# A change to a kernel

A Trainium2 kernel in raw Bass for eight cores. Each change is traced through the code before it is run; then its result is given, and at the end why.

## The inputs

From the reference program:

~~~python
D_MODEL = 1024
BATCH = 1
SEQ = 512
DEPTH = 1
PLE_DIM = 256
D_CONV = 512
CONV_A_WIDTH = 3
N_HEADS = 4
HEAD_K = 128
HEAD_V = 128
D_DN_K = N_HEADS * HEAD_K
D_DN_V = N_HEADS * HEAD_V
CONV_DN_WIDTH = 3
CHUNK = 64
D_FF = 4 * D_MODEL
EPS = 1e-6
SPLITS = (D_CONV, D_CONV, D_CONV, 2 * D_DN_K + D_DN_V, D_DN_V,
          N_HEADS, N_HEADS, N_HEADS, N_HEADS, D_MODEL, D_MODEL)
D_IN_PROJ = sum(SPLITS)
kernel_name = "hybrid_gated_conv_deltanet_encoder_block"
_drawn_inputs = setup_inputs
def setup_inputs(seed: int = 0) -> dict:
    key = jax.random.key(seed)
    ks = jax.random.split(key, 24)
    L = DEPTH
    f32 = jnp.float32
    def dense(k, fan_in, fan_out):
        return jax.random.normal(k, (L, fan_in, fan_out), f32) * fan_in ** -0.5
    def gain(k, n):
        return 1.0 + 0.02 * jax.random.normal(k, (L, n), f32)
    a_log_f = jnp.log(jax.random.uniform(ks[5], (L, N_HEADS), f32, 1.0, 16.0))
    a_log_b = jnp.log(jax.random.uniform(ks[6], (L, N_HEADS), f32, 1.0, 16.0))
    def dt_bias(k):
        u = jax.random.uniform(k, (L, N_HEADS), f32)
        dt = jnp.exp(u * (jnp.log(0.1) - jnp.log(0.001)) + jnp.log(0.001))
        return dt + jnp.log(-jnp.expm1(-dt))
    return {
        "x": jax.random.normal(ks[0], (BATCH, SEQ, D_MODEL), f32),
        "p": jax.random.normal(ks[1], (DEPTH, BATCH, SEQ, PLE_DIM), f32),
        "g_mix": gain(ks[2], D_MODEL),
        "w_in": dense(ks[3], D_MODEL, D_IN_PROJ),
        "conv_a": jax.random.normal(ks[4], (L, CONV_A_WIDTH, D_CONV), f32) * CONV_A_WIDTH ** -0.5,
        "conv_qkv": jax.random.normal(ks[7], (L, CONV_DN_WIDTH, 2 * D_DN_K + D_DN_V), f32) * CONV_DN_WIDTH ** -0.5,
        "a_log_f": a_log_f,
        "a_log_b": a_log_b,
        "dt_bias_f": dt_bias(ks[8]),
        "dt_bias_b": dt_bias(ks[9]),
        "g_dn_norm": gain(ks[10], HEAD_V),
        "w_a_out": dense(ks[11], D_CONV, D_MODEL),
        "w_dn_out": dense(ks[12], D_DN_V, D_MODEL),
        "w_o": dense(ks[13], D_MODEL, D_MODEL),
        "g_ffn": gain(ks[14], D_MODEL),
        "w_ff1": dense(ks[15], D_MODEL, D_FF),
        "w_ff2": dense(ks[16], D_FF, D_MODEL),
        "g_ple": gain(ks[17], D_MODEL),
        "w_ple_gate": dense(ks[18], D_MODEL, D_MODEL),
        "w_ple_proj": dense(ks[19], PLE_DIM, D_MODEL),
        "g_final": 1.0 + 0.02 * jax.random.normal(ks[20], (D_MODEL,), f32),
    }
def setup_inputs(seed=0):
    import zlib
    import numpy as np
    out = dict(_drawn_inputs(seed))
    spreads = {}
    factors = {'g_mix': 2.929,
     'a_log_f': 24.317,
     'g_dn_norm': 35.199,
     'g_ffn': 13.674,
     'g_ple': 200.0,
     'g_final': 25.949,
     'dt_bias_f': 51.32,
     'w_ple_gate': 24.48,
     'p': 8.0,
     'w_ple_proj': 8.0}
    for name, (base, spread) in spreads.items():
        noise = np.random.default_rng([zlib.crc32(name.encode()), seed]).standard_normal(out[name].shape)
        drawn = base * np.exp(spread * noise) if base else spread * noise
        out[name] = __import__('jax').numpy.asarray(drawn.astype(out[name].dtype))
    for name, factor in factors.items():
        out[name] = (out[name] * factor).astype(out[name].dtype)
    return out
~~~

## The kernel

This version passes the check below. Parts that the changes do not touch are left out, as marked.

~~~python
from contextlib import ExitStack
import numpy as np
import concourse.bass as bass
from concourse import mybir
ALU = mybir.AluOpType
ACT = mybir.ActivationFunctionType
F32 = mybir.dt.float32
F32R = mybir.dt.float32r
P = 128
N_CORES = 8
SEQ = 512
D = 1024
KD = D // P
H = 4
C = 64
CW = C + 2
CH = SEQ // C
XC = CH * CW
# ... lines 19 to 24 left out
DIRS = 2
D_FF = 4 * D
EPS = 1e-6
OWN = slice(C, P)
# ... lines 29 to 34 left out
SLAB = 2048
PW = 512
KS = SLAB // PW
KV_SLABS = 4
KV_TILES = 2 * KV_SLABS
# ... lines 40 to 63 left out
C_GMIX, C_GFFN, C_GPLE, C_GFIN = 0, 8, 16, 24
# ... lines 65 to 76 left out
M_ID = 0
# ... lines 78 to 135 left out
def make_schedule():
# ... lines 137 to 164 left out
    last = [("kv", H + 3, k) for k in range(KD)]
# ... lines 166 to 168 left out
    is_unit = lambda st: st[0] in ("kv", "unit", "halo")
# ... lines 170 to 181 left out
    upto(("kv", H, KD - 1))
    s += [("key_factors",), ("key_roots",), ("make_k", 0), ("make_k", 1)]
    upto(("kv_norm", H))
    s += [("split", H + 2), ("seed",), ("level", 1), ("first_inverse",), *(("kv", H + 1, k) for k in range(KD)),
          ("kv_norm", H + 1), *(("kv", H + 2, k) for k in range(KD)), ("split", H + 3)]
# ... lines 187 to 200 left out
    upto(("tokens", KV_TILES - 1))
# ... lines 202 to 221 left out
    s += rest
    s += [*job_units(pg)[:5], ("row_norm", 1), *job_units(pg)[5:], ("evac", pg)]
    return s + [("final",)]
# ... lines 225 to 230 stand in the diff
for _n, _step in enumerate(SCHEDULE):
    if _step[0] in ("unit", "halo"):
        _mms = (unit_matmuls if _step[0] == "unit" else halo_matmuls)(*_step[1:])
        for _i, _at in enumerate(_mms):
            LAST_USE[AT_SLAB[_at][0]] = _n, _i, _step, len(_mms)
            if AT_SLAB[_at][0] not in LOADS:
                LOADS.append(AT_SLAB[_at][0])
ENDS_AT = {}
for _s, (_n, _i, _step, _len) in sorted(LAST_USE.items(), key=lambda item: item[1][:2]):
    _j = _step[1]
    if _i == _len - 1 and not any(st[0] == _step[0] and st[1] == _j for st in SCHEDULE[_n + 1:]):
        SLAB_END[_s] = "job", _j
    else:
        SLAB_END[_s] = "used", _ended
# ... lines 245 to 251 stand in the diff
for _s in LOADS:
    _at = min(FREE_FROM)
    FREE_FROM.remove(_at)
    _, SLOT[_s], FREED_BY[_s] = _at
    USE[_s] = sum(SLOT[_o] == SLOT[_s] for _o in SLOT) - 1
    _last = LAST_USE[_s][0] if _s >= KV_SLABS else \
        SCHEDULE.index(("split", 2 * _s + 1) if _s else ("first_split", 1, 1))
    FREE_FROM.append((_last, SLOT[_s], _s))
def encoder_block(nc, x_in, x_own, p_own, stream, cols_in, masks_in, out):
    with ExitStack() as ctx:
        def sb(name, shape, dt=F32, stack=ctx):
            return stack.enter_context(nc.sbuf_tensor(name, shape, dt))
        def sem(name):
            return ctx.enter_context(nc.semaphore(name))
        ring_a = sb("ring_a", [P, SLOTS_A, SLAB])
# ... lines 267 to 269 left out
        ones = sb("ones", [P, P])
        n_own = sb("n_own", [P, KD, CW])
        p_t = sb("p_t", [P, 2, C])
        h_t = sb("h_t", [P, KD, C])
        h_tok = sb("h_tok", [P, PW])
# ... lines 275 to 281 left out
        beta = sb("beta", [P, NB, DIRS * H])
# ... lines 283 to 298 left out
        ring_c = sb("ring_c", [P, 2, SLAB])
        yx = sb("yx", [P, 2, GROUPS, GB, H, C])
        y, ax = yx[:, 0], yx[:, 1]
        a_wide = sb("a_wide", [P, SLAB])
        z_wide = sb("z_wide", [P, SLAB])
        own_decay = sb("own_decay", [P, H, C])
        first = ExitStack()
        xn = sb("xn", [P, KD, XC], F32, first)
        n_hi = sb("n_hi", [P, KD, XC], F32R, first)
        n_lo = sb("n_lo", [P, KD, XC], F32R, first)
        kv_hi = sb("kv_hi", [P, 2, SLAB // 2], F32R, first)
        kv_lo = sb("kv_lo", [P, 2, SLAB // 2], F32R, first)
        sq_x = sb("sq_x", [P, 1 + SQ_BUFS, XC], F32, first)
        rs = sb("rs", [P, 2, XC], F32, first)
        first.close()
        ring_b = sb("ring_b", [P, SLOTS_B, SLAB])
# ... lines 315 to 320 left out
        mixed = sb("mixed", [P, KD, C])
        sig = sb("sig", [P, 2, H, C])
        sig_d = sb("sig_d", [P, KD, C])
        ple = sb("ple", [P, KD, C])
# ... lines 325 to 327 left out
        q_sb = mixed[:].rearrange("p k n -> p (k n)")[:, 0:H * CW].rearrange("p (i n) -> p i n", n=CW)
        c_sb = ple[:, 0:H]
        halo_t = sig_d[:].rearrange("p k n -> p (k n)")[:, 0:KD * HALO_M].rearrange("p (k n) -> p k n", n=HALO_M)
# ... lines 331 to 358 left out
        o_acc, w_end, state = (by_head(k_lin, i) for i in (0, 1, 3))
        states = (state, w_end)
        o_junk = w_end
        merged, hg, out_sb = (k_lin[:, i * PW:(i + 1) * PW].rearrange("p (k n) -> p k n", n=C) for i in range(3))
# ... lines 363 to 369 stand in the diff
        extra = ctx.enter_context(nc.psum_tensor("extra", [P, 4, PW], F32))
        ident = masks[:, M_ID:M_ID + P]
        incl, strict, halves = (
            [masks[:, at + d * P:at + (d + 1) * P] for d in range(2)] for at in (M_INCL, M_STRICT, M_HALF))
        fold = masks[:, M_FOLD:M_FOLD + C]
        inc64 = [masks[:, M_INC64 + d * C:M_INC64 + (d + 1) * C] for d in range(DIRS)]
        off = [masks[:, M_OFF + l * C:M_OFF + (l + 1) * C] for l in range(LEVELS)]
        dirs = masks[:, M_DIR:M_DIR + NB * C].rearrange("p (b n) -> p b n", b=NB)
        in_half = [off[GROW][:, (1 - h) * Q:(1 - h) * Q + 1] for h in range(2)]
        x_in_s = [sem(f"x_landed{i}") for i in range(4)]
# ... lines 380 to 385 stand in the diff
        nown_s, nhi_s, nlo_s, w16_s, spread_s, kvn_s, head_s = (sem(n) for n in (
            "own_norm_made", "input_hi_made", "input_lo_made", "small_weights_scaled", "rstd_copied", "kv_normed",
            "head0_landed"))
# ... lines 389 to 396 stand in the diff
        kk_s, gap_s, gev_s, join_s, x_s, xt_s, tri_s = (by_group(n) for n in (
            "kk_done", "gap_done", "gap_copied", "x_joined", "x_made", "x_turned", "xt_widened"))
        ident32_s, seed_s, n_s, krun_s = (sem(n) for n in (
            "ident32_made", "seed_made", "level_made", "decayed_keys_made"))
        gx_s = by_group("gates_spread")
        scol_s, trix_s, ownx_s = sem("scan_columns_made"), sem("scan_inverse"), sem("own_inverse")
        maps_s, wmap_s, umap_s, link_s, smap_s = (sem(n) for n in (
            "maps_done", "w_map_made", "u_map_made", "links_done", "step_map_made"))
        step_s, sta_s, std_s, kept_s = (sem(n) for n in (
            "step_done", "state_made_by_scalar", "state_made_by_vector", "state_kept"))
        qkp_s, qkd_s, oqk_s = sem("own_qk_done"), sem("own_qk_decayed"), sem("own_qk_masked")
        rows_s, orow_s, oqp_s, oq_s, oin_s, oc_s, odiag_s = (sem(n) for n in (
            "own_rows_done", "own_rows_made", "own_q_done", "own_q_made", "own_o_done", "own_o_copied",
            "own_rstd_diagonal"))
        osq_s, omean_s, oroot_s, orstd_s, oturn_s, yd_s = (sem(n) for n in (
            "o_squared", "o_mean", "o_root", "o_rstd", "o_turned", "y_dn_made"))
        used_s, job_s, evac_s, turned_s = (sem(n) for n in (
            "slab_used", "job_done", "job_copied", "job_turned"))
        halo_s, qin_s, bxin_s, bx_s, ya_s, hres_s = (sem(n) for n in (
            "halo_made", "q_in", "bx_in", "bx_made", "ya_made", "residual_added"))
        fin_s = [sem(f"turned_read{i}") for i in range(2)]
        qtap_s, qs_s, qsq_s, gated_s, dmul_s, hadd_s, hg_s, hsq_s = (sem(n) for n in (
            "q_convolved", "q_silu", "q_squared", "a_gated", "merged", "ple_added", "residual_scaled",
            "residual_squared"))
        relu_s = sem("relu_made")
        htok_s, xturn_s, xtok_s, psig_s, fdiag_s, fturn_s = (sem(n) for n in (
            "token_residual_added", "x_own_turned", "x_own_copied", "ple_gate_made",
            "final_diagonal", "final_turned"))
        rsum_s, rvar_s, rroot_s, rrstd_s = (sem(n) for n in ("row_summed", "row_variance", "row_root", "row_rstd"))
        fsum_s, fvar_s, froot_s, done_s = (sem(n) for n in ("final_summed", "final_variance", "final_root",
                                                            "out_made"))
        dv_s, pl_s = sem("vector_steps"), sem("pool_steps")
        gate_x = (y, ax)
        def slab(s):
            r = SLOT[s]
            if r < SLOTS_A:
                return ring_a[:, r]
            if r < SLOTS_A + SLOTS_B:
                return ring_b[:, r - SLOTS_A]
            return late_slots[r - SLOTS_A - SLOTS_B]
        def wait_slab(eng, s):
            eng.wait_ge(slab_s[SLOT[s]], 16 * (USE[s] + 1))
        def residual_job(j):
            return JOBS[j][0][0] in ("wo", "f2")
        def wait_read(eng, j):
            if residual_job(j):
                eng.wait_ge(hres_s, 2 * sum(residual_job(i) for i in range(j + 1)))
            else:
                n = TURNS.index(j)
# ... lines 446 to 448 left out
        def tokens_of(j):
            return tok_sb[:, TURNS.index(j) % 2, :]
        def columns(t, c):
            return t[:, c * (PW // 2):(c + 1) * (PW // 2)]
        def kv_weights(i):
            return slab(i // 2).rearrange("p (k n) -> p k n", k=KD)[:, :, (i % 2) * P:(i % 2 + 1) * P]
# ... lines 455 to 459 left out
        def by_depth(t, i):
            return t[:, i % 2, :].rearrange("p (k n) -> p k n", k=KD)
        def depths(h):
            return slice(h * H, (h + 1) * H)
        def kv_psum(i):
            return dense[:, 2 * (i % 2):2 * (i % 2) + 2, 0:XC // 2]
# ... lines 466 to 478 left out
        def spread_over(m):
            return m.unsqueeze(1).unsqueeze(1).broadcast_to([P, GB, H, C])
# ... lines 481 to 484 left out
        def quarter(t):
            return slice(t * Q, (t + 1) * Q)
        def level_masked(eng, l):
            return eng.tensor_tensor(n_wide[l % 2], a_sets, off[l].unsqueeze(1).broadcast_to([P, SH, C]), ALU.mult)
        def small_cols(at, n):
            return cols[:, at:at + n]
        def over(col, n):
            return col.unsqueeze(len(col.shape)).broadcast_to([*col.shape, n])
        def over_group(m, p=slice(0, P), n=GH):
            return m[p].unsqueeze(1).broadcast_to([p.stop - p.start, n, C])
# ... lines 495 to 498 left out
        def half(e):
            return slice(e * C, (e + 1) * C)
        def heads_of(t):
            return t.rearrange("p (h n) -> p h n", h=H)
        def turned(j):
            return dense[:, 2 + TURNS.index(j) % 2, :]
        def turned_pair(j):
            return turned(j).rearrange("p (i e n) -> p i e n", i=H, e=2)
        def by_block(t):
            return t.rearrange("p (e i) n -> p i e n", e=2)
        def tiles(a, i):
            return a[:, i * H:(i + 1) * H, :]
        block = ctx.enter_context(nc.Block())
        @block.sync
# ... lines 513 to 519 stand in the diff
                elif by == "maps":
                    sp.wait_ge(maps_s, NB + 1)
                elif by == "scan":
                    sp.wait_ge(step_s, 5)
                elif by is not None and by < KV_SLABS:
                    for i in (2 * by, 2 * by + 1):
                        wait_split(sp, i)
# ... lines 527 to 533 stand in the diff
            for i in range(4):
                sp.dma_start(xn[:, 2 * i:2 * i + 2, :], x_in[:, 2 * i:2 * i + 2, :]).then_inc(x_in_s[i], 16)
                if i == 0:
                    sp.dma_start(first, from_first).then_inc(head_s, 16)
                elif i == 1:
                    sp.dma_start(second, from_second).then_inc(slab_s[SLOT[0]], 16)
            sp.dma_start(masks[:, 0:P], masks_in[:, 0:P]).then_inc(ident_s, 16)
            load(1)
            sp.dma_start(masks[:, P:], masks_in[:, P:N_KEPT]).then_inc(masks_in_s, 16)
            sp.dma_start(h_t[:], x_own).then_inc(own_in_s, 16)
            sp.dma_start(p_t[:], p_own).then_inc(p_in_s, 16)
            for s in LOADS[2:SLOTS_A]:
                load(s)
            for s in LOADS[SLOTS_A:]:
                load(s)
            for i in range(2):
                sp.wait_ge(done_s, i + 1)
                sp.dma_start(tiles(out, i), tiles(out_sb, i)).then_inc(out_s, 16)
            sp.wait_ge(out_s, 2 * 16)
        @block.tensor
        def _(pe):
            mm = nc.tensor.matmul
            def sums():
                pe.wait_ge(ones_s, 1)
                pe.wait_ge(ssq_s, KD - 1)
                for c in range(CH):
                    mm(extra[0:CW, 1, c:c + 1], sq_x[:, 0, c * CW:(c + 1) * CW], ones[:, 0:1], start=True, stop=True)
                for c in range(CH):
                    b, e = divmod(c, 2)
                    last = mm(extra[half(e), 1, CH + b:CH + b + 1], sq_x[:, 0, c * CW + 1:c * CW + 1 + C], ones[:, 0:1],
                              start=True, stop=True)
                last.then_inc(ssum_s, 1)
            def norm():
                pe.wait_ge(diag_s, 1)
                for a in range(2):
                    last = mm(extra[:, 2 + a, 0:XC // 2], ones[0:CW, :], rs[0:CW, 1, a * (XC // 2):(a + 1) * (XC // 2)],
                              start=True, stop=True)
                last.then_inc(rstd_s, 1)
            def kv(i, k):
# ... lines 573 to 576 left out
                elif k == 0:
                    wait_split(pe, i)
                    pe.wait_ge(kvn_s, i - 1)
                w = slice(k * P, (k + 1) * P)
                first_k, last_k = k == 0, k == KD - 1
                for a in range(2):
                    t = slice(a * (XC // 2), (a + 1) * (XC // 2))
                    o = kv_psum(i)[:, a, :]
                    mm(o, kv_hi[:, i % 2, w], n_hi[:, k, t], start=first_k, stop=False)
                    mm(o, kv_hi[:, i % 2, w], n_lo[:, k, t], start=False, stop=False)
                    last = mm(o, kv_lo[:, i % 2, w], n_hi[:, k, t], start=False, stop=last_k)
                if last_k:
                    last.then_inc(kv_s, 1)
            def small(k):
# ... lines 591 to 598 left out
                if k == KD - 1:
                    last.then_inc(ba_s, 1)
# ... lines 601 to 613 left out
            def gate_sums():
                pe.wait_ge(g_s, 1)
# ... lines 616 to 621 left out
            def decay(g):
                pe.wait_ge(gx_s[g], DIRS)
                if g == 0:
                    pe.wait_ge(bac_s, 1)
# ... lines 626 to 732 left out
            def own_qk_():
# ... lines 734 to 737 left out
                four(lambda h: extra[OWN, 0, HC + h:HC + h + 1], lambda h: q_sq[:, h, :], lambda h: ones[:, 0:1])\
                    .then_inc(qkp_s, 1)
            def rows():
                pe.wait_ge(umap_s, 2)
                mm(extra[:, 1, :], ones[OWN, :], own_diag_lin[OWN, :], start=True, stop=True).then_inc(rows_s, 1)
            def own_q_():
                pe.wait_ge(oqk_s, DIRS)
                pe.wait_ge(wmap_s, 2)
                for d, w in ((0, w_map[0]), (1, w_back)):
                    for h in range(H):
                        last = mm(extra[:, 0, (d * H + h) * C:(d * H + h + 1) * C], w[OWN, h, :], own_qk[OWN, d, h, :],
                                  start=True, stop=True)
                last.then_inc(oqp_s, 1)
            def own_out():
# ... lines 752 to 755 left out
                for h in range(H):
                    mm(o(h), own_qk[OWN, 0, h, :], v_tok[OWN, 0, h, :], start=h % 2 == 0, stop=False)
                    mm(o(h), own_qk[OWN, 1, h, :], u_back[OWN, h, :], start=False, stop=False)
# ... lines 759 to 762 left out
                for h in range(H):
                    last = mm(o(h), own_q_last[:, h, :], states[CH % 2][:, h, :], start=False, stop=h % 2 == 1)
# ... lines 765 to 772 left out
            def wait_source(what, i, k):
                if what == "pp":
                    pe.wait_ge(p_in_s, 16)
                elif what == "wa":
                    pe.wait_ge(ya_s, 1)
                elif what == "wd":
                    pe.wait_ge(yd_s, 1)
                elif what == "wo":
# ... lines 781 to 784 left out
                elif what == "f1":
                    pe.wait_ge(hg_s, k // H + 1)
                elif what == "f2":
                    wait_read(pe, job_at("f1", k // H // 2 * 2))
                elif what == "pg":
# ... lines 790 to 796 stand in the diff
                if j >= 2:
                    pe.wait_ge(evac_s, j - 1)
                else:
                    pe.wait_ge(kvn_s, KV_TILES - 1)
            def unit(j, k):
                what, i, nk = PANELS[PANEL_AT[JOBS[j][0]]]
                if k == 0:
                    wait_bank(j)
                    if j == 0:
                        pe.wait_ge(nown_s, 1)
# ... lines 807 to 810 left out
                for e, at in enumerate(unit_matmuls(j, k)):
                    x = src[:, at[1], 1:1 + C] if src is n_own else src[:, at[1], :]
                    last = mm(dense[half(e), j % 2, :], x, weights(*at), start=k == 0, stop=last_unit)
# ... lines 814 to 817 left out
            def halo(j, r):
# ... lines 819 to 823 left out
                last_r = (r + 1) * HALO_GROUPS == KD * (len(JOBS[j]) - 1)
                for n, (t, k) in enumerate(mms):
                    s, at = AT_SLAB[t, k]
                    last = mm(dense[n * HALO_M:(n + 1) * HALO_M, j % 2, :], halo_t[:, k, :],
                              slab(s)[:, at * PW:(at + 1) * PW], start=r == 0, stop=last_r)
# ... lines 829 to 832 left out
            def turn(j):
                pe.wait_ge(evac_s, j + 1)
                n_turn = TURNS.index(j)
                if n_turn >= 2:
                    wait_read(pe, TURNS[n_turn - 2])
                else:
                    pe.wait_ge(kvn_s, KV_TILES)
                kind = JOBS[j]
                for i in range(H):
                    src = tokens_of(j)[:, i * P:(i + 1) * P]
                    if kind[0] == "halo":
                        n = 2 * (len(kind) - 1)
                        last = mm(turned(j)[:, i * n:(i + 1) * n], src, (halo_sum if n == 2 else halo_sel)[:], start=True,
                                  stop=True)
                    elif len(kind) == 1:
                        last = mm(turned(j)[:, i * C:(i + 1) * C], src, fold, start=True, stop=True)
                    else:
                        last = nc.tensor.transpose(turned(j)[:, i * P:(i + 1) * P], src, ident)
                last.then_inc(turned_s, 1)
            def own_turn():
                pe.wait_ge(own_in_s, 16)
                pe.wait_ge(oturn_s, 1)
                for k in range(KD):
                    e, i = divmod(k, H)
                    last = mm(extra[half(e), 1, i * P:(i + 1) * P], h_t[:, k, :], ident, start=True, stop=True)
                last.then_inc(xturn_s, 1)
            def row_norm(r):
                pe.wait_ge(hsq_s, r + 1)
                for e in range(2):
# ... lines 862 to 876 stand in the diff
                     "step": step, "own_qk": own_qk_, "rows": rows, "own_q": own_q_, "own_out": own_out,
                     "o_turn": o_turn, "unit": unit, "halo": halo, "turn": turn, "own_turn": own_turn,
                     "row_norm": row_norm, "final": final}
            for what, *at in SCHEDULE:
# ... lines 881 to 883 left out
        def _(act):
            A = nc.scalar.activation
            def two_parts(j):
                if j == 0:
                    act.wait_ge(ones_s, 1)
                    A(rs[:, 1, 0:1], ones[:, 0:1], ACT.Sqrt)
# ... lines 890 to 893 left out
            def square(j):
                for k in (2 * j, 2 * j + 1):
                    if k > SQ_BUFS:
                        act.wait_ge(ssq_s, k - SQ_BUFS)
# ... lines 898 to 908 left out
            def norm():
                act.wait_ge(rstd_s, 1)
                A(in_banks(rs[:, 0, :]), extra[:, 2:4, 0:XC // 2], ACT.Copy).then_inc(spread_s, 1)
# ... lines 912 to 934 left out
            def gates_in():
                act.wait_ge(cols_in_s, 16)
                A(tiny[:, 5, 0:8], small_cols(C_ALOG, 8), ACT.Exp).then_inc(aexp_s, 1)
                act.wait_ge(bac_s, 1)
                A(beta[:], ba[:, :, 0:8], ACT.Exp, scale=-1.0).then_inc(bexp_s, 1)
                act.wait_ge(abs_s, 1)
                A(tiny[:, 1, :], tiny[:, 0, :], ACT.Exp, scale=-1.0).then_inc(exp_s, 1)
# ... lines 942 to 1008 left out
            def evac(j):
# ... lines 1010 to 1014 left out
                if what in DIRECT:
                    to, how = {"wa": (mixed_tok, ACT.Copy), "ga": (sig_tok, ACT.Sigmoid), "gd": (sigd_tok, ACT.Sigmoid),
# ... lines 1017 to 1023 left out
                    A(to, src, how).then_inc(evac_s, 1)
                    return
                if what == "pg":
                    act.wait_ge(rrstd_s, 2)
                    wait_read(act, job_at("f1", D_FF // PW - 1))
# ... lines 1029 to 1031 left out
                    for c in range(2):
                        act.wait_ge(hadd_s, c + 1)
# ... lines 1034 to 1041 left out
                else:
                    act.wait_ge(tok_s, KV_TILES - 1 + n)
# ... lines 1044 to 1057 left out
            def finish(j):
# ... lines 1059 to 1061 left out
                if what == "q_halo":
# ... lines 1063 to 1065 left out
                    act.wait_ge(kv_s, KV_TILES)
# ... lines 1067 to 1070 left out
                if what in ("wo", "f2"):
                    r = what == "f2"
                    act.wait_ge(htok_s, r + 1)
                    A(sq_tok, h_tok[:], ACT.Square, accum_out=row_sq[:, r:r + 1]).then_inc(hsq_s, 1)
                    return
                act.wait_ge(turned_s, TURNS.index(j) + 1)
                if what == "q":
                    A(q_sb[:, :, 1:1 + C], src[:, :, 0], ACT.Copy).then_inc(qin_s, 1)
                    A(c_sb, src[:, :, 1], ACT.Copy).then_inc(fin_s[TURNS.index(j) % 2], 1)
                elif what == "b":
                    A(b_sb[:, :, 1:1 + C], src[:, :, 0], ACT.Copy).then_inc(bxin_s, 1)
                elif what == "b_halo":
                    A(halo_sb[:], turned(j)[:, 0:4 * H].rearrange("p (i n) -> p i n", n=4), ACT.Copy)\
                        .then_inc(fin_s[TURNS.index(j) % 2], 1)
# ... lines 1085 to 1091 left out
                elif what == "z":
                    A(z_silu[:], turned(j)[:, 0:HC].rearrange("p (i n) -> p i n", n=C), ACT.Silu)\
                        .then_inc(fin_s[TURNS.index(j) % 2], 1)
# ... lines 1095 to 1106 left out
        def _(dve):
            V = nc.vector
            steps = [0]
            def link(ins):
                steps[0] += 1
                ins.then_inc(dv_s, 1)
                dve.wait_ge(dv_s, steps[0])
# ... lines 1114 to 1118 left out
            def two_parts(j):
                if j == 0:
                    dve.wait_ge(cols_in_s, 16)
                    w16 = cols[:, C_W16:C_W16 + KD * 16].rearrange("p (k n) -> p k n", k=KD)
                    V.tensor_tensor(w16, w16, over(small_cols(C_GMIX, KD), 16), ALU.mult).then_inc(w16_s, 1)
# ... lines 1124 to 1127 left out
            def square(j):
                for k in range(max(2 * j, 1), 2 * j + 2):
                    dve.wait_ge(sqx_s, k + 1)
                    if k > 1:
                        dve.wait_ge(ssq_s, k - 1)
                    V.tensor_tensor(sq_x[:, 0, :], sq_x[:, 0, :], sq_x[:, 1 + (k - 1) % SQ_BUFS, :], ALU.add)\
                        .then_inc(ssq_s, 1)
# ... lines 1135 to 1138 left out
            def roots():
                dve.wait_ge(ssum_s, 1)
                by_chunk = [rs[0:CW, 0, i * CH:(i + 1) * CH] for i in range(4)]
                by_block = [tiny[:, i, 0:NB] for i in (0, 1, 2, 4)]
                V.tensor_scalar(by_chunk[0], extra[0:CW, 1, 0:CH], 1.0 / D, EPS, ALU.mult, ALU.add)
                V.tensor_scalar(by_block[0], extra[:, 1, CH:CH + NB], 1.0 / D, EPS, ALU.mult, ALU.add).then_inc(var_s, 1)
# ... lines 1145 to 1147 left out
                V.tensor_tensor(rs[0:CW, 1, :].rearrange("p (c n) -> p c n", n=CW), over(by_chunk[3], CW),
                                ident[0:CW, 0:CW].unsqueeze(1).broadcast_to([CW, CH, CW]), ALU.mult).then_inc(diag_s, 1)
                link(rsqrt_steps(*by_block))
            def own_norm():
                for k in range(KD):
                    last = V.scalar_tensor_tensor(n_own[:, k, :], xn[:, k, CW:2 * CW], gain(k), rs[:, 0, CW:2 * CW],
                                                  ALU.mult, ALU.mult)
                last.then_inc(nown_s, 1)
# ... lines 1156 to 1165 left out
            def tokens(i):
# ... lines 1167 to 1170 left out
                V.tensor_tensor(v_tok[:, :, i - H, :], extra[:, 3, :].rearrange("p (b n) -> p b n", b=NB),
                                over(length, P), ALU.mult).then_inc(vcopy_s, 1)
# ... lines 1173 to 1176 left out
            def gates_in():
                dve.wait_ge(ba_s, 1)
                V.tensor_tensor(ba[:], extra[:, 0, 0:NB * 16].rearrange("p (b n) -> p b n", b=NB),
                                over(tiny[:, 4, 0:NB], 16), ALU.mult).then_inc(bac_s, 1)
                dve.wait_ge(bac_s, 1)
                al = gate[:].rearrange("p c n -> p (c n)")
                dt = small_cols(C_DTB, 8).unsqueeze(1).broadcast_to([P, NB, 8])
                link(V.tensor_tensor(gate[:], ba[:, :, 8:16], dt, ALU.add))
                V.scalar_tensor_tensor(tiny[:, 0, :], al, -1.0, al, ALU.mult, ALU.max).then_inc(abs_s, 1)
            def log_decays():
                al = gate[:].rearrange("p c n -> p (c n)")
                e, r, t, z = (tiny[:, i, :] for i in range(1, 5))
                dve.wait_ge(exp_s, 1)
                link(V.tensor_scalar(r, e, 2.0, None, ALU.add))
                link(V.reciprocal(t, r))
# ... lines 1192 to 1197 left out
                link(V.tensor_scalar(al, al, 0.0, None, ALU.max))
                link(V.scalar_tensor_tensor(al, r, 2.0, al, ALU.mult, ALU.add))
                dve.wait_ge(aexp_s, 1)
                ea = tiny[:, 5, 0:8].unsqueeze(1).broadcast_to([P, NB, 8])
# ... lines 1202 to 1208 stand in the diff
                V.tensor_scalar(sq, k_sq[:], EPS, None, ALU.add).then_inc(ksum_s, 1)
                dve.wait_ge(ksum_s, 1)
                link(V.reciprocal(inv_sq, sq))
                for d in range(DIRS):
                    last = V.tensor_tensor(c1[:, :, d, :], beta[:, :, d * H:(d + 1) * H],
                                           inv_sq.rearrange("p (c h) -> p c h", c=NB), ALU.mult)
                link(last)
                for d in range(DIRS):
                    last = V.tensor_tensor(minus_c1[:, d], c1[:, :, d, :], over(small_cols(C_ROW + d * NB, NB), H), ALU.mult)
# ... lines 1218 to 1221 left out
            def key_lengths():
                sq, root, rec, length = (k_cols[:, i, :] for i in range(4))
                dve.wait_ge(kroot_s, 1)
                link(V.reciprocal(rec, root))
# ... lines 1226 to 1228 left out
            def scan_columns():
                dve.wait_ge(ecol_s, 1)
                flags = lambda at, d, n: over(small_cols(at + d * n, n), H)
                for d in range(DIRS):
                    V.tensor_tensor(c1_end[:, d], c1[:, :, d, :], e_cols[:, 1, d], ALU.mult)
                    V.tensor_tensor(run[:, d], e_cols[:, 0, d], flags(C_RUN, d, NB), ALU.mult)
                    flag = small_cols(C_TOT + d * CH, CH).rearrange("p (e b) -> p e b", e=2)
                    V.tensor_tensor(total[:, d], e_cols[:, 2:4, d], over(flag, H), ALU.mult)
# ... lines 1237 to 1247 left out
            def spread(g):
                gates = gate[:, g * GB:(g + 1) * GB, 0:H]
                dve.wait_ge(g_s, 1)
                dve.wait_ge(masks_in_s, 16)
                V.tensor_tensor(gate_x[0][:, g], over(gates, C), inc64[0].unsqueeze(1).unsqueeze(1)
                                .broadcast_to([P, GB, H, C]), ALU.mult).then_inc(gx_s[g], 1)
# ... lines 1254 to 1259 left out
            def decay(g):
                dve.wait_ge(dexp_s, g + 1)
                if g == 0:
                    link(V.tensor_tensor(a_own, a_t[:, 0, 0], inc64[1].unsqueeze(1).broadcast_to([P, H, C]), ALU.mult))
                link(V.tensor_tensor(a_t[:, g], a_t[:, g], dirs[:, g * GB:(g + 1) * GB].unsqueeze(2)
                                     .broadcast_to([P, GB, H, C]), ALU.mult))
# ... lines 1266 to 1269 left out
            def seed():
# ... lines 1271 to 1274 left out
                V.tensor_tensor(xt_c, xt_c, ident32[:].unsqueeze(1).broadcast_to([P, SH, Q]), ALU.add).then_inc(seed_s, 1)
# ... lines 1276 to 1293 left out
            def cross2(g):
# ... lines 1295 to 1301 left out
                if g == 1:
                    dve.wait_ge(trix_s, GROUPS)
                    dve.wait_ge(kv_s, KV_TILES)
# ... lines 1305 to 1366 left out
            def o_norm():
# ... lines 1368 to 1374 left out
                x, root, t, to = (o_t[OWN, i, :] for i in range(1, 5))
# ... lines 1376 to 1378 left out
                rsqrt_steps(x, root, t, to).then_inc(orstd_s, 1)
                dve.wait_ge(orstd_s, 1)
                V.tensor_tensor(o_diag[OWN], over(to, C), over_group(fold, OWN, H), ALU.mult).then_inc(odiag_s, 1)
# ... lines 1382 to 1393 left out
            def finish(j):
# ... lines 1395 to 1397 left out
                if what == "q_halo":
                    dve.wait_ge(turned_s, TURNS.index(j) + 1)
                    dve.wait_ge(qin_s, 1)
                    V.tensor_copy(q_sb[:, :, 0:CW:CW - 1], turned(j)[:, 0:2 * H].rearrange("p (i n) -> p i n", n=2))\
                        .then_inc(fin_s[TURNS.index(j) % 2], 1)
                    wait_read(dve, j)
                    taps = lambda n: over(small_cols(C_CONVQ + n * 3 * H, H), C)
# ... lines 1405 to 1407 left out
                elif what == "b":
                    dve.wait_ge(turned_s, TURNS.index(j) + 1)
                    dve.wait_ge(bxin_s, 1)
                    V.tensor_tensor(bx[:, :, 1:1 + C], b_sb[:, :, 1:1 + C], src[:, :, 1], ALU.mult)\
                        .then_inc(fin_s[TURNS.index(j) % 2], 1)
                elif what == "b_halo":
# ... lines 1414 to 1417 left out
                elif what == "wd":
                    dve.wait_ge(turned_s, TURNS.index(j) + 1)
                    V.tensor_copy(tiles(merged, 0), src[:, :, 0]).then_inc(dmul_s, 1)
                    V.tensor_copy(tiles(merged, 1), src[:, :, 1]).then_inc(fin_s[TURNS.index(j) % 2], 1)
                elif what in ("wo", "f2"):
                    dve.wait_ge(turned_s, TURNS.index(j) + 1)
# ... lines 1424 to 1426 left out
                    for i in range(2):
                        V.tensor_tensor(tiles(h_t, i), tiles(h_t, i), src[:, :, i], ALU.add).then_inc(hres_s, 1)
# ... lines 1429 to 1433 left out
                elif what == "f1":
                    n = kind[0][1] // 2
                    dve.wait_ge(relu_s, n + 1)
                    V.tensor_tensor(by_block(hid[:, n * KD:(n + 1) * KD, :]), relu[n % 2][:].rearrange("p e i n -> p i e n"),
                                    src, ALU.mult).then_inc(fin_s[TURNS.index(j) % 2], 1)
            def evac(j):
                what = JOBS[j][0][0]
                if what == "wa":
                    wait_direct(dve, "wa")
                    V.tensor_tensor(mixed_tok, mixed_tok, sig_tok, ALU.mult).then_inc(gated_s, 1)
                elif what == "wd":
                    dve.wait_ge(job_s, j + 1)
                    dve.wait_ge(turned_s, TURNS.index(j) - 1)
                    wait_direct(dve, "gd")
                    dve.wait_ge(gated_s, 1)
                    link(V.tensor_tensor(sigd_tok, dense[:, j % 2, :], sigd_tok, ALU.mult))
                    V.tensor_tensor(tokens_of(j), sigd_tok, mixed_tok, ALU.add).then_inc(evac_s, 1)
                elif what == "pg":
                    wait_direct(dve, "pp")
                    dve.wait_ge(hsq_s, 2)
                    for c in range(2):
                        dve.wait_ge(psig_s, c + 1)
                        link(V.tensor_tensor(columns(sig_tok, c), columns(sig_tok, c), columns(ple_tok, c), ALU.mult))
                        V.tensor_tensor(columns(fin_tok, c), columns(h_tok, c), columns(sig_tok, c), ALU.add)\
                            .then_inc(hadd_s, 1)
            def row_norm(r):
                dve.wait_ge(rsum_s, r + 1)
                x, root, q = (row_t[:, i:i + 1] for i in range(3))
                V.tensor_scalar(x, extra[:, 0, 0:1], 1.0 / D, EPS, ALU.mult, ALU.add).then_inc(rvar_s, 1)
# ... lines 1463 to 1479 stand in the diff
                     "key_factors": key_factors, "key_lengths": key_lengths, "scan_columns": scan_columns, "spread": spread,
                     "decay": decay, "kk": kk, "make_k": make_k,
                     "seed": seed, "level": level, "grow": grow, "join": join, "cross": cross, "cross2": cross2, "maps": maps,
                     "links": links, "base": base, "step": state_made, "own_qk": own_qk_, "rows": rows, "own_q": own_q_,
                     "o_norm": o_norm, "o_turn": o_turn, "finish": finish, "evac": evac, "row_norm": row_norm,
                     "final": final}
            for what, *at in SCHEDULE:
# ... lines 1487 to 1489 left out
        def _(pool):
            G = nc.gpsimd
            steps = [0]
            def link(ins):
                steps[0] += 1
                ins.then_inc(pl_s, 1)
                pool.wait_ge(pl_s, steps[0])
            def two_parts(j):
                if j == 0:
                    G.memset(ones[:], 1.0).then_inc(ones_s, 1)
# ... lines 1500 to 1502 left out
            def spread(g):
                pool.wait_ge(g_s, 1)
                pool.wait_ge(masks_in_s, 16)
                gates = gate[:, g * GB:(g + 1) * GB, H:2 * H]
                G.tensor_tensor(gate_x[1][:, g], over(gates, C), inc64[1].unsqueeze(1).unsqueeze(1)
                                .broadcast_to([P, GB, H, C]), ALU.mult).then_inc(gx_s[g], 1)
            def finish(t):
                if JOBS[t][1:2] != (("b", 0),):
                    return
                def tap(to, j):
                    link(G.tensor_tensor(to, bx[:, :, j:j + C], over(small_cols(C_CONVA + j * H, H), C), ALU.mult))
# ... lines 1514 to 1521 left out
            def halo_make():
                pool.wait_ge(kv_s, KV_TILES)
                pool.wait_ge(conv_s, KV_TILES - 1)
                pool.wait_ge(nown_s, 1)
# ... lines 1526 to 1533 left out
            for what, *at in SCHEDULE:
# ... lines 1535 to 1586 left out
def kernel(**inputs):
# ... lines 1588 to 1596 left out
    def part(at, n=PW):
# ... lines 1598 to 1605 left out
    stream = np.concatenate([heads(k_at), heads(v_at),
# ... lines 1607 to 1611 left out
    for at, name in ((C_GMIX, "g_mix"), (C_GFFN, "g_ffn"), (C_GPLE, "g_ple"), (C_GFIN, "g_final")):
# ... lines 1613 to 1616 left out
    for at, f, b in ((C_ALOG, "a_log_f", "a_log_b"), (C_DTB, "dt_bias_f", "dt_bias_b")):
# ... lines 1618 to 1624 left out
    for core in range(N_CORES):
# ... lines 1626 to 1639 left out
~~~

## The check

Each version is built for the chip and then run in the instruction-level simulator with its race detector on. The run must end, and the outputs must be finite and agree with the reference within bounds. A version can fail by a data race, a semaphore race, a deadlock, NaN or inf, wrong values, a read of memory that it has not written, or a refusal by the build. The simulator fills memory that was never written with NaN and refuses most reads of bytes that still belong to an earlier tile. The race detector takes semaphore waits and drains, with what follows from them, as order. Queue order serves between TensorE's matmuls and transposes, except in the row-tile case below; on another engine it does not order a compute instruction's write after an earlier compute instruction's read, whatever the distance. It also counts as data races, when nothing orders them, two engines on one PSUM bank and 32-partition quadrant, reads included; two matmuls from different row tiles of one tiling mode into one bank and quadrant; and two Pool instructions in which different Q7 cores both read or both write the same 16 partitions, the cores being counted from each operand's start partition. A wait on an engine's compute instruction covers its earlier compute instructions. Most reads of SBUF or PSUM bytes last written under another tensor's name are refused, padding included.

## Change 1, to the kernel above

~~~diff
--- before.py
+++ after.py
@@ -225,6 +225,7 @@
 SCHEDULE = make_schedule()
 SLOTS_A, SLOTS_B, SLOTS_C = 5, 7, 5
 SLOTS = SLOTS_A + SLOTS_B + SLOTS_C
+INPUT_SLOTS = KD * XC // SLAB
 LOADS = list(range(KV_SLABS))
 LAST_USE, SLAB_END = {}, {}
 _ended = 0
@@ -245,7 +246,8 @@
         ENDS_AT[_step, _i] = _ended
         _ended += 1
 FREE_FROM = [(-1, i, None) for i in range(SLOTS_A)]
-FREE_FROM += [(SCHEDULE.index(("kv", KV_TILES - 1, KD - 1)), SLOTS_A + i, "kv") for i in range(SLOTS_B)]
+FREE_FROM += [(SCHEDULE.index(("small", KD - 1)), SLOTS_A + i, "input") for i in range(INPUT_SLOTS)]
+FREE_FROM += [(SCHEDULE.index(("kv", KV_TILES - 1, KD - 1)), SLOTS_A + i, "kv") for i in range(INPUT_SLOTS, SLOTS_B)]
 FREE_FROM += [(SCHEDULE.index(("cross2", GROUPS - 1)), SLOTS_A + SLOTS_B + i, "inverse") for i in range(3)]
 FREE_FROM += [(SCHEDULE.index(("maps", NB - 1)), SLOTS - 2, "maps"), (SCHEDULE.index(("step", 4)), SLOTS - 1, "scan")]
 SLOT, FREED_BY, USE = {}, {}, {}
@@ -363,7 +365,7 @@
         fin_tok = k_lin[:, 3 * PW:4 * PW]
         mixed_tok, sigd_tok, ple_tok = (t[:].rearrange("p k n -> p (k n)") for t in (mixed, sig_d, ple))
         sig_tok = sig[:].rearrange("p e i n -> p (e i n)")
-        sq_tok, diag_tok = out_sb[:].rearrange("p k n -> p (k n)"), mixed_tok[:, 0:P]
+        sq_tok, rstd_tok = out_sb[:].rearrange("p k n -> p (k n)"), sigd_tok[0:C, 0:C]
         o_diag = own_x[:, 0]
         yd = w_end[:, :, 0:C]
         dense = ctx.enter_context(nc.psum_tensor("dense", [P, 4, PW], F32))
@@ -380,6 +382,7 @@
         own_in_s, p_in_s, cols_in_s, masks_in_s, ident_s = (sem(n) for n in (
             "x_own_landed", "p_landed", "cols_landed", "masks_landed", "ident_landed"))
         slab_s = [sem(f"slab_landed{i}") for i in range(SLOTS)]
+        last_s = [sem(f"last_quarter_landed{i}") for i in range(KS - 1)]
         ones_s, out_s = sem("ones_made"), sem("out_stored")
         sqx_s, ssq_s, ssum_s, var_s, root_s, diag_s, rstd_s = (sem(n) for n in (
             "x_squared", "squares_added", "squares_summed", "variance_made", "root_made", "rstd_diagonal", "rstd_spread"))
@@ -389,8 +392,8 @@
         fhi_s, flo_s, khi_s, klo_s, kv_s, tap_s, conv_s, silu_s = (sem(n) for n in (
             "first_hi_made", "first_lo_made", "kv_hi_made", "kv_lo_made", "kv_tile_done", "centre_tap", "kv_convolved", "kv_silu"))
         tok_s, kcopy_s, vcopy_s, ksq_s = (sem(n) for n in ("kv_turned", "k_copied", "v_copied", "k_squared"))
-        ba_s, bac_s, bexp_s, beta_s, aexp_s, abs_s, exp_s, g_s = (sem(n) for n in (
-            "small_done", "small_copied", "beta_exp", "beta_made", "a_exp", "alpha_abs", "alpha_exp", "gate_made"))
+        ba_s, bac_s, bexp_s, aexp_s, abs_s, exp_s, g_s = (sem(n) for n in (
+            "small_done", "small_copied", "beta_exp", "a_exp", "alpha_abs", "alpha_exp", "gate_made"))
         gsum_s, ecol_s, ksum_s, kroot_s = (sem(n) for n in ("gate_summed", "decay_columns", "k_sq_made", "k_root"))
         dsum_s, dexp_s, owndec_s = (sem(n) for n in ("decay_summed", "decay_made", "own_decay_made"))
         by_group = lambda name: [sem(f"{name}{g}") for g in range(GROUPS)]
@@ -513,7 +516,11 @@
         def _(sp):
             def load(s):
                 by = FREED_BY[s]
-                if by == "kv":
+                if by == "input":
+                    sp.wait_ge(ba_s, 1)
+                    sp.wait_ge(nown_s, 1)
+                    sp.wait_ge(ssq_s, KD - 1)
+                elif by == "kv":
                     sp.wait_ge(kv_s, KV_TILES)
                 elif by == "inverse":
                     sp.wait_ge(trix_s, GROUPS)
@@ -527,7 +534,12 @@
                 elif by is not None:
                     what, n = SLAB_END[by]
                     sp.wait_ge(job_s if what == "job" else used_s, n + 1)
-                sp.dma_start(slab(s), stream[s]).then_inc(slab_s[SLOT[s]], 16)
+                if s == LOADS[-1]:
+                    for i in range(KS):
+                        at = slice(i * PW, (i + 1) * PW)
+                        sp.dma_start(slab(s)[:, at], stream[s][:, at]).then_inc([*last_s, slab_s[SLOT[s]]][i], 16)
+                else:
+                    sp.dma_start(slab(s), stream[s]).then_inc(slab_s[SLOT[s]], 16)
             sp.dma_start(cols[:], cols_in).then_inc(cols_in_s, 16)
             (first, second), (from_first, from_second) = (
                 [t[:, i * (SLAB // 2):(i + 1) * (SLAB // 2)] for i in range(2)] for t in (slab(0), stream[0]))
@@ -790,7 +802,9 @@
                     pe.wait_ge(hg_s, k // H + 3)
             def weights(t, k):
                 s, at = AT_SLAB[t, k]
-                if at == 0:
+                if s == LOADS[-1] and at < KS - 1:
+                    pe.wait_ge(last_s[at], 16)
+                elif at == (KS - 1 if s == LOADS[-1] else 0):
                     wait_slab(pe, s)
                 return slab(s)[:, at * PW:(at + 1) * PW]
             def wait_bank(j):
@@ -862,15 +876,18 @@
                     last = mm(extra[half(e), 0, 0:1], fold, row_sq[:, r:r + 1], start=True, stop=True)
                 last.then_inc(rsum_s, 1)
             def final():
+                for c in range(2):
+                    pe.wait_ge(hadd_s, c + 1)
+                    for i in (2 * c, 2 * c + 1):
+                        last = nc.tensor.transpose(extra[:, 2 + c, i * P:(i + 1) * P], fin_tok[:, i * P:(i + 1) * P], ident)
+                    last.then_inc(fturn_s, 1)
                 pe.wait_ge(hsq_s, 4)
                 for e in range(2):
                     for c in range(2):
                         last = mm(extra[half(e), 0, 1:2], fold, row_sq[:, 2 + c:3 + c], start=c == 0, stop=c == 1)
                 last.then_inc(fsum_s, 1)
                 pe.wait_ge(fdiag_s, 1)
-                for i in range(H):
-                    last = mm(extra[:, 2, i * P:(i + 1) * P], fin_tok[:, i * P:(i + 1) * P], diag_tok, start=True, stop=True)
-                last.then_inc(fturn_s, 1)
+                mm(extra[:, 1, 0:C], ones[0:C, :], rstd_tok, start=True, stop=True).then_inc(rstd_s, 1)
             parts = {"sums": sums, "norm": norm, "kv": kv, "small": small, "tokens": tokens, "gate_sums": gate_sums,
                      "decay": decay,
                      "kk": kk, "grow": grow, "join": join, "cross": cross, "cross2": cross2, "maps": maps, "links": links, "base": base,
@@ -1202,7 +1219,7 @@
                 V.scalar_tensor_tensor(gate[:], gate[:], -1.0, ea, ALU.mult, ALU.mult).then_inc(g_s, 1)
                 dve.wait_ge(bexp_s, 1)
                 link(V.tensor_scalar(beta[:], beta[:], 1.0, None, ALU.add))
-                V.reciprocal(beta[:], beta[:]).then_inc(beta_s, 1)
+                link(V.reciprocal(beta[:], beta[:]))
             def key_factors():
                 dve.wait_ge(ksq_s, NB * H)
                 sq, inv_sq = k_cols[:, 0, :], k_cols[:, 4, :]
@@ -1463,17 +1480,24 @@
                 dve.wait_ge(rroot_s, r + 1)
                 rsqrt_steps(x, root, q, row_t[:, 4 + r:5 + r]).then_inc(rrstd_s, 1)
             def final():
+                def scaled(c):
+                    dve.wait_ge(fturn_s, c + 1)
+                    at = slice(2 * c, 2 * c + 2)
+                    gains = small_cols(C_GFIN, KD).rearrange("p (e i) -> p i e", e=2)
+                    return V.tensor_tensor(by_block(mixed[:])[:, at], extra[:, 2 + c, :].rearrange("p (i e n) -> p i e n", i=H, e=2)
+                                           [:, at], over(gains[:, at], C), ALU.mult)
+                scaled(0)
                 dve.wait_ge(fsum_s, 1)
                 x, root, q, to = (row_t[:, i:i + 1] for i in (0, 1, 2, 6))
                 V.tensor_scalar(x, extra[:, 0, 1:2], 1.0 / D, EPS, ALU.mult, ALU.add).then_inc(fvar_s, 1)
+                scaled(1)
                 dve.wait_ge(froot_s, 1)
                 link(rsqrt_steps(x, root, q, to))
-                V.tensor_scalar(diag_tok, ident, to, None, ALU.mult).then_inc(fdiag_s, 1)
-                dve.wait_ge(fturn_s, 1)
-                turned_out = extra[:, 2, :].rearrange("p (i e n) -> p i e n", i=H, e=2)
+                V.tensor_scalar(rstd_tok, ident[0:C, 0:C], to[0:C], None, ALU.mult).then_inc(fdiag_s, 1)
+                dve.wait_ge(rstd_s, 2)
                 for i in range(2):
-                    V.tensor_tensor(tiles(out_sb, i), turned_out[:, :, i], over(small_cols(C_GFIN + i * H, H), C), ALU.mult)\
-                        .then_inc(done_s, 1)
+                    V.tensor_tensor(tiles(out_sb, i), tiles(mixed, i), extra[:, 1, 0:C].unsqueeze(1).broadcast_to([P, H, C]),
+                                    ALU.mult).then_inc(done_s, 1)
             parts = {"two_parts": two_parts, "square": square, "first_split": first_split, "roots": roots,
                      "own_norm": own_norm, "split": split, "kv_norm": kv_norm,
                      "kv_conv": kv_conv, "tokens": tokens, "gates_in": gates_in, "log_decays": log_decays,
~~~

### Trace

1. Hunks in order.
- Schedule: `INPUT_SLOTS`, with some `ring_b` slots released at `("small", KD - 1)`, tagged "input".
- `diag_tok` (in `mixed`) becomes `rstd_tok = sigd_tok[0:C, 0:C]`.
- Semaphores: `last_s` (3) added, `beta_s` dropped.
- SP `load`: "input" branch; last slab sent as four DMAs.
- PE `weights`: waits per quarter.
- PE `final`: transposes into `extra` banks 2 and 3, sums into bank 0, rstd rows into bank 1.
- DVE `log_decays`: `link` replaces the `beta_s` increment.
- DVE `final`: `scaled(c)` into `mixed`, then a product into `out_sb`.

2. Slot arithmetic. XC = 8·66 = 528, so KD·XC = 4224 floats and `INPUT_SLOTS` = 4224 // 2048 = 2. `xn` heads the closed `first` stack and takes 16896 bytes per partition. `ring_b` opens where that stack opened; its first two slots end at 16384 bytes. They cover only `xn`, not `n_hi`. Slot 2 of `ring_b` (16384 to 24576) touches the last 512 bytes of `xn` and then `n_hi`; it keeps the "kv" tag and `kv_s >= KV_TILES`.

3. Can a slab land in `xn` while something still reads it? Readers of `xn` that are printed or implied: the squares, the hi/lo parts, the small products, `own_norm`. SP waits `ssq_s >= 7`: DVE's addition for k=7 waits `sqx_s >= 8`, so all eight ACT squares are covered. `nown_s` covers `own_norm` and, as a wait on an engine's compute instruction covers its earlier compute instructions, the DVE work of `two_parts` before it. `ba_s` covers PE's small products and whatever PE executed earlier.

4. The bodies of `two_parts` on ACT and DVE are partly left out. An ACT hi part feeding a lo part that DVE or PE waits for would be covered through these semaphores. The printed lines show no uncovered reader. Halo work on Pool waits `nown_s`, consistent with reading `n_own`. No later printed line names `xn`.

5. Does the SP queue now block itself? The first five loads have `by` None and contain all four kv slabs. An "input" load waits on x, `cols`, the identity part of `masks` and kv-phase work, none of which needs a later load. The greedy `min(FREE_FROM)` gets slots earlier than before, so no load is made to wait on a later use. Tuples have distinct slot numbers, so no comparison reaches the mixed third field. The string "input" is caught before `by < KV_SLABS`. Nothing here closes a cycle.

6. Last slab. With KS = 4, quarters 0, 1, 2 increment `last_s[0..2]` by 16, and quarter 3 increments `slab_s[SLOT[s]]`, keeping its total at 16·(USE+1). In `weights`, at=0,1,2 wait `last_s[at] >= 16`; at=3 reaches `wait_slab`. For other slabs the condition is still `at == 0`. Each in-flight DMA has its own semaphore, the form the Trainium skill's DMA page asks for ("one semaphore per in-flight slot"). Slices [0:512], [512:1024], [1024:1536], [1536:2048] match the reads. The halo path uses `slab(s)` directly, but the schedule ends with `pg` units, so the last slab is a unit slab.

7. `beta_s`. Readers printed: `key_factors` on DVE. `link(V.reciprocal(...))` waits on DVE for its completion before continuing, so the bytes are ordered for `c1`. No printed wait on `beta_s` remains.

8. PE `final`. For c=0: `hadd_s >= 1`, transposes i=0,1 into bank 2 columns 0..255, reading `fin_tok` columns 0..255, exactly `columns(fin_tok, 0)`. For c=1: `hadd_s >= 2`, i=2,3 into bank 3 columns 256..511. `fturn_s` goes 1, 2. Input and output are fp32, legal for a transpose.

9. Could an older reader of bank 3 or bank 1 still be active? `hadd_s` follows all earlier DVE work, and DVE waited `psig_s` from ACT before it, so earlier ACT reads are covered. `own_turn`, the late user of bank 1, is many waits earlier. While DVE reads bank 2, PE writes bank 3 and bank 0; DVE reads bank 3 only after `fturn_s >= 2`. DVE reads bank 0 after `fsum_s`, and PE then waits `fdiag_s`. No bank × quadrant is shared by two engines at one time.

10. Values. `scaled(0)`: `by_block(mixed[:])[:, 0:2]` is [P,2,2,64]; the PSUM view is [P,2,2,64]; gains `p (e i) -> p i e` gives [P,2,2], spread to 64. Column i·128+f of half e is feature (4e+i)·128+f, hence gain column and `mixed` block 4e+i: they agree. One PSUM tensor input, one SBUF: legal.

11. `rstd_tok` is 64×64 diagonal from `ident[0:C, 0:C]` and `to[0:C]`; `fold` has put both halves' sums in each half, so partitions 0..63 hold full token values. `ones[0:C, :]` with it gives rstd[n] on all 128 partitions in bank 1 columns 0..63. The product broadcasts this over H blocks of `tiles(mixed, i)`. The output is x·gain·rstd, as before.

12. Is `rstd_s` reused unsafely? `norm` raises it to 1 and ACT waits 1; the second increment lies far behind work depending on that wait. DVE's wait at 2 needs both. One meaning per value.

13. DVE read-after-write on `mixed`: `scaled(0)` and `scaled(1)` precede `link(rsqrt_steps(...))`, whose wait covers earlier DVE instructions; `rstd_s` adds a second route. Write over earlier reads: `mixed_tok` and `sigd_tok` were last read in `evac` of "wd", whose `evac_s` goes through PE and back by `turned_s`; `q_sb` and `halo_t` are earlier views. `scaled(1)` after `fvar_s` does not touch `row_t`.

14. `out_sb` aliases `sq_tok`: ACT's squares are covered by `hsq_s >= 4`, `fsum_s`, then DVE. `done_s` still reaches 2. Semaphores grow by two in total, far under 256, the core's count, of which some are reserved, so the room left to the kernel is smaller and is not counted here.

15. Weighing: no fault follows from the printed lines. The riskiest access is the early slab DMA over `xn`, closed by `sp.wait_ge(ba_s, 1)`, `sp.wait_ge(nown_s, 1)` and `sp.wait_ge(ssq_s, KD - 1)`; the residue is an unseen Pool or ACT reader, which would be a data race. The forecast is a pass.

Verdict before the run: it passes the check (chance of passing: 84 in 100).

### Result

The version passed the check. It also gave the right result on a Trainium2 chip.

## Why change 1 passed

A near version failed with a data race:

~~~text
PsumBankConflict: PSUM bank conflict (core 0): PE WRITE(extra) and the earlier DVE READ(extra) both use PSUM bank 6, partitions 0-31, and nothing orders them: the earlier instruction is DVE instruction #266 and engine PE is only synchronized with DVE instructions through #265.
Prior Instruction I-2879 : DVE TensorTensor wait:S[final_turned]>=1 out=[dt.float32@mixed_set:[[512, 128], [64, 2], [256, 2], [1, 64]]] in=[dt.float32@extra_set+1024:[[2048, 128], [1, 256]], dt.float32@cols_set+24:[[265, 128], [1, 2], [4, 2], [0, 64]]] op=AluOpType.mult 
[cut]
~~~

From that version to this one:

~~~diff
--- before.py
+++ after.py
@@ -880,5 +880,5 @@
                     pe.wait_ge(hadd_s, c + 1)
                     for i in (2 * c, 2 * c + 1):
-                        last = nc.tensor.transpose(extra[:, 2, i * P:(i + 1) * P], fin_tok[:, i * P:(i + 1) * P], ident)
+                        last = nc.tensor.transpose(extra[:, 2 + c, i * P:(i + 1) * P], fin_tok[:, i * P:(i + 1) * P], ident)
                     last.then_inc(fturn_s, 1)
                 pe.wait_ge(hsq_s, 4)
@@ -888,5 +888,5 @@
                 last.then_inc(fsum_s, 1)
                 pe.wait_ge(fdiag_s, 1)
-                mm(extra[:, 3, 0:C], ones[0:C, :], rstd_tok, start=True, stop=True).then_inc(rstd_s, 1)
+                mm(extra[:, 1, 0:C], ones[0:C, :], rstd_tok, start=True, stop=True).then_inc(rstd_s, 1)
             parts = {"sums": sums, "norm": norm, "kv": kv, "small": small, "tokens": tokens, "gate_sums": gate_sums,
                      "decay": decay,
@@ -1485,5 +1485,5 @@
                     at = slice(2 * c, 2 * c + 2)
                     gains = small_cols(C_GFIN, KD).rearrange("p (e i) -> p i e", e=2)
-                    return V.tensor_tensor(by_block(mixed[:])[:, at], extra[:, 2, :].rearrange("p (i e n) -> p i e n", i=H, e=2)
+                    return V.tensor_tensor(by_block(mixed[:])[:, at], extra[:, 2 + c, :].rearrange("p (i e n) -> p i e n", i=H, e=2)
                                            [:, at], over(gains[:, at], C), ALU.mult)
                 scaled(0)
@@ -1497,5 +1497,5 @@
                 dve.wait_ge(rstd_s, 2)
                 for i in range(2):
-                    V.tensor_tensor(tiles(out_sb, i), tiles(mixed, i), extra[:, 3, 0:C].unsqueeze(1).broadcast_to([P, H, C]),
+                    V.tensor_tensor(tiles(out_sb, i), tiles(mixed, i), extra[:, 1, 0:C].unsqueeze(1).broadcast_to([P, H, C]),
                                     ALU.mult).then_inc(done_s, 1)
             parts = {"two_parts": two_parts, "square": square, "first_split": first_split, "roots": roots,
~~~

The easiest place to break was the overlap that the change adds. Once `fturn_s` reaches 1, DVE runs `scaled(0)` on the first turned pair while PE transposes the second. PE's only wait between the two pairs is `hadd_s` at 2, and DVE raised that before `scaled(0)`, so nothing orders this read against those writes.

The passing version keeps them apart by bank: the transposes write `extra[:, 2 + c, ...]` and `scaled(c)` reads `extra[:, 2 + c, :]`. The read is in bank 2 of `extra` while the writes are in bank 3.

The near version used `extra[:, 2, ...]` for both. Its message names a DVE read at `extra_set+1024`, element 1024 = 2 · 512, behind `final_turned` at 1. That is `scaled(0)`, instruction #266; PE is synchronized through #265 only. With the four banks of `dense` ahead, bank 6 is bank 2 of `extra`. The read takes columns 0 to 255 and the second pair writes 256 to 511, so the columns are disjoint and the bank alone decides.

The Trainium skill's PSUM page and the message agree: two engines on one bank and quadrant collide, disjoint columns included. The later write to bank 1 waits for `fdiag_s`, which follows both scaled products.

The trace in hindsight. Step 9 decided it: "While DVE reads bank 2, PE writes bank 3 and bank 0" is the very separation that the near version lacks, and step 8 had recounted the banks and columns. Step 4 rested on left-out bodies of `two_parts`; the pass settles for the simulator its doubt about an unseen Pool or ACT reader of `xn`. Step 6's halo remark and step 7's dropped `beta_s` also lean on lines left out. Step 14 gave "far under 256" without a total; the growth of two is right, three added and one dropped. Step 15 called the slab DMA over `xn` the riskiest access, but the near version's failure lay in the bank split of step 9.

To carry over. When a change lets VectorE consume one part of a PSUM result while TensorE still produces the next, check that the parts lie in different banks or 32-partition quadrants, or that TensorE waits for the read; disjoint columns of one bank and quadrant are not enough.
